# A change to a kernel

A Trainium2 kernel in raw Bass. Each change is traced through the code before it is run; then its result is given, and at the end why.

## The inputs

From the reference program:

~~~python
D_MODEL = 1024
BATCH = 1
SEQ = 256
DEPTH = 1
N_HEADS = 16
N_KV_GROUPS = 4
HEADS_PER_GROUP = N_HEADS // N_KV_GROUPS
D_QK = 96
D_V = 64
CMP_BLOCK = 32
CMP_STRIDE = 16
CMP_HIDDEN = 256
SLC_BLOCK = 64
SLC_TOPN = 16
SLC_QUERY_BLOCK = 64
WINDOW = 512
WIN_QUERY_BLOCK = 128
ATTN_SCALE = D_QK ** -0.5
FORCE_BONUS = 1e6
N_BUCKETS = 32
MAX_DISTANCE = 128
CONV_CHANNELS = D_MODEL
CONV_WIDTH = 31
PEER_HEADS = 8
PEER_NKEYS = 128
PEER_EXPERTS = PEER_NKEYS * PEER_NKEYS
PEER_DQ = 256
PEER_TOPK = 16
PEER_TOKEN_BLOCK = 128
Q_COLS = N_HEADS * D_QK
K_COLS = N_KV_GROUPS * D_QK
V_COLS = N_KV_GROUPS * D_V
NSA_GATE_COLS = 3 * N_HEADS
GLU_COLS = 2 * CONV_CHANNELS
MERGE_COLS = 2 * D_MODEL
IN_SPLITS = (Q_COLS, K_COLS, K_COLS, K_COLS, V_COLS, V_COLS, V_COLS, NSA_GATE_COLS, GLU_COLS, MERGE_COLS)
IN_COLS = sum(IN_SPLITS)
NORM_EPS = 1e-6
NEG_INF = -1e30
kernel_name = 'hybrid_nsa_conformer_peer_block'
~~~

The reference program's inputs, by name, type and shape:

~~~text
x: float32 [1, 256, 1024]
c: float32 [1, 1024]
w_ada: float32 [1, 1024, 6144]
b_ada: float32 [1, 6144]
g_pre_mix: float32 [1, 1024]
g_post_mix: float32 [1, 1024]
g_pre_ffn: float32 [1, 1024]
g_post_ffn: float32 [1, 1024]
rel_table: float32 [32, 16]
w_in: float32 [1, 1024, 7600]
cmp_w1k: float32 [1, 3072, 256]
cmp_w2k: float32 [1, 256, 96]
cmp_pos_k: float32 [1, 32, 96]
cmp_w1v: float32 [1, 2048, 256]
cmp_w2v: float32 [1, 256, 64]
cmp_pos_v: float32 [1, 32, 64]
w_attn_out: float32 [1, 1024, 1024]
conv_w: float32 [1, 31, 1, 1024]
conv_b: float32 [1, 1024]
conv_ln_g: float32 [1, 1024]
conv_ln_b: float32 [1, 1024]
w_conv_out: float32 [1, 1024, 1024]
w_out: float32 [1, 1024, 1024]
peer_wq: float32 [1, 1024, 2048]
peer_subkeys: float32 [1, 8, 2, 128, 128]
peer_u: float32 [1, 16384, 1024]
peer_v: float32 [1, 16384, 1024]
~~~

## The kernel

This version passes the check below. Parts that the changes do not touch are left out, as marked.

~~~python
from contextlib import ExitStack
import numpy as np
import concourse.bass as bass
from concourse import mybir
F32 = mybir.dt.float32
I32 = mybir.dt.int32
U32 = mybir.dt.uint32
ALU = mybir.AluOpType
ACT = mybir.ActivationFunctionType
AX = mybir.AxisListType.X
P = 128
D = 1024
DT = D // P
SEQ = 256
TT = SEQ // P
# ... lines 16 to 28 left out
BUCKETS = 32
MAXDIST = 128
TAPS = 31
PADT = TAPS - 1
PH = 8
NK = 128
TOPK = 16
NE = PH * TOPK
REV = 2 * SEQ - 1
COPIES = 16
EPS = 1e-6
NEG = -1e30
RING = 8
ROUND = 8
CH = 4
CPT = NE // CH
HU = 1
SEG = HU * TOPK // CH
UNITS = TT * CPT // SEG
CO_FIRST = 2
CO_UNITS = [(j, ks) for j in range(CO_FIRST, DT)
            for ks in ((range(0, 4), range(4, 8)) if j % 3 == 1 else (range(0, 3), range(3, 6), range(6, 8)))]
CO_END = {n: j for n, (j, ks) in enumerate(CO_UNITS) if DT - 1 in ks}
T_GLU, T_MERGE, T_QUAD, T_VC, T_V, T_CO, T_AO, T_OUT, T_WQ, TILES = 0, 16, 32, 53, 55, 63, 71, 79, 87, 103
BLK = P - DQK
EVACS = [1] * T_QUAD + [2] * (T_VC - T_QUAD) + [4] * (T_V - T_VC)
T_REV, T_W1 = 28, T_V
SOON, SLOTS, LATE = 12, 16, 84
ATTN_FREE, MERGED_FREE, OUT_FREE = 2, 6, 8
STEPS = [(m, (0,)) for m in range(6)]
for _m in (0, 2, 4):
    STEPS += [(_m, (1,)), (_m + 1, (1,)), (_m + 6, (0, 1)), (_m + 7, (0, 1))]
STEPS += [(m, (0, 1)) for m in range(12, 2 * PH)]
# ... lines 62 to 68 stand in the diff
NCOLS = C_CW + TAPS * DT
VHALF = (2 * GROUPS * DV + 3 * HEADS) // 2
def row_places():
    order, place, before, seen = list(range(SOON)), [], [], {}
    for n in range(TT * NE):
        if n == LATE:
            order = list(range(SOON, SLOTS)) + order
        s = order.pop(0)
        order.append(s)
        place.append(s)
        before.append(seen.get(s, (0, -1)))
        seen[s] = (before[n][0] + 1, n)
    return place, before
PLACE, BEFORE = row_places()
WQ_PLACES = (RING + DT, RING + DT + 1, 6, 7, RING + DT + 2, RING + DT + 3)
def tile_places():
    place, turn, prior, last = [], [], [], {}
    for n in range(TILES):
        m = n - T_WQ
        s = n % RING if n < T_OUT else RING + n - T_OUT if m < 0 else WQ_PLACES[m % 6]
        place.append(s)
        prior.append(last.get(s, -1))
        turn.append(turn[prior[n]] + 1 if s in last else 1)
        last[s] = n
    return place, turn, prior
SLOT, TURN, PRIOR = tile_places()
def used(n):
    return n + 1 if n < T_WQ else T_WQ + 1 + WQ_ORDER.index(n - T_WQ)
OUT_BANK = (2, 6)
MERGE_BANK = [4, 0, 1, 5] + [4, 5] * 2
MERGE_BANK_BEFORE = [max((q for q in range(n) if MERGE_BANK[q] == MERGE_BANK[n]), default=-1)
                     for n in range(TT * DT // 2)]
def landed(n):
    return 16 * (BEFORE[n][0] + 1)
def shares_of(c):
    return [(s, s + 1) for s in range(CH)] if c >= TT * CPT - LAST else [(0, CH)]
def shares_done(c):
    return c + (CH - 1) * max(0, c - (TT * CPT - LAST))
# ... lines 107 to 113 left out
    def link(self, ins):
        self.eng.wait_ge(self.sem, self.add(ins))
    def enter(self, i, per):
        self.base, self.per = self.n + self.k, per
        self.n, self.k = self.base + i * per, 0
    def leave(self, times):
        assert self.k == self.per, self.k
        self.n, self.k = self.base + self.per * times, 0
def build(nc, a, out):
    ctx = ExitStack()
    with ctx:
        def sb(name, shape, dt=F32):
            return ctx.enter_context(nc.sbuf_tensor(name, shape, dt))
        def sem(name):
            return ctx.enter_context(nc.semaphore(name))
        ring = sb("ring", [P, RING, D])
        arena = sb("arena", [P, 12, D])
        front = arena[:, 0:4, :].rearrange("p a b -> p (a b)")
        upad_ = front[:, 0:DT * (PADT + SEQ)]
        vcf = front[:, DT * (PADT + SEQ):DT * (PADT + SEQ) + GROUPS * SEQ]
        vcT = vcf.rearrange("p (g t) -> p g t", g=GROUPS)
        adaw = arena[:, 4:12, :]
        w1 = arena[:, 4:12, :].rearrange("p a b -> p (a b)").rearrange("p (l n) -> p l n", n=HID)
        x = sb("x", [P, TT, D])
        hT = sb("hT", [P, DT, SEQ])
        qk = sb("qk", [P, HEADS * SEQ + GROUPS * 3 * SEQ])
        qf = qk[:, 0:HEADS * SEQ]
        qT = qf.rearrange("p (h t) -> p h t", t=SEQ)
        kT_ = qk[:, HEADS * SEQ:]
        kT = kT_.rearrange("p (g b t) -> p g b t", g=GROUPS, b=3)
        subk = kT_[:, D:D + 2 * PH * NK].rearrange("p (m k) -> p m k", k=NK)
        V = sb("V", [P, TT, 2 * GROUPS * DV])
        gates = sb("gates", [P, TT, 3, HEADS])
# ... lines 147 to 163 stand in the diff
        h2T = qT[:, 4:12, :]
        xs = sc[:, 0:2048].rearrange("p (t d) -> p t d", t=TT)
        ohr = sc[0:BUCKETS + 1, 2048:2560]
        cact = sc[:, 3072:4096]
        kcA, kcB, vcAB = (sc[:, 1024 * i:1024 * i + 1024] for i in range(3))
        ssb = sc[:, :].rearrange("p (t m k) -> p t m k", t=TT, k=NK)
        pair = sb("pair", [P, 2 * D])
        S = pair[:, :].rearrange("p (u b t) -> p u b t", u=4, b=2)
        revsb = pair[0:HEADS, 0:512]
        junk = sc[:, 0:1024]
        tmp = pair[:, D:2 * D]
        squares = [junk, yf[:, 0:D]]
        PT = arena[:, 4:8, :].rearrange("p a b -> p (a b)").rearrange("p (u k t) -> p u k t", u=2, t=512)
        scaled = [sc[:, 1024:2048], sc[:, 1024:2048]]
        spare = sb("spare", [P, 2 * D])
        PcT = spare[:, 1024:2048].rearrange("p (u t) -> p u t", u=2)
        htok = spare[0:NCG, 0:512].rearrange("p (u n) -> p u n", u=2)
        tbc = spare[:, 512:512 + TT * HEADS * NCMP].rearrange("p (t h n) -> p t h n", t=TT, h=HEADS)
        rowat = [qk[:, 3 * D:5 * D], pair[:, :]]
        rowat += [ring[:, 2 * i:2 * i + 2, :].rearrange("p a b -> p (a b)") for i in range(3)]
        rowat += [hT[:, :, :].rearrange("p a b -> p (a b)")]
        rowat += [arena[:, 2 * i:2 * i + 2, :].rearrange("p a b -> p (a b)") for i in range(6)]
        rowat += [ring[:, 6:8, :].rearrange("p a b -> p (a b)"), spare[:, :], qk[:, 5 * D:7 * D], qk[:, 0:2 * D]]
        tile_at = [ring[:, i, :] for i in range(RING)]
        tile_at += [arena[:, i, :] for i in (8, 9, 10, 11, 4, 5, 6, 7)]
        tile_at += [spare[:, 0:D], spare[:, D:2 * D],
                    V[:, :, :].rearrange("p a b -> p (a b)"), yf[:, D:2 * D]]
        cols = sb("cols", [P, NCOLS])
        mod = sb("mod", [P, 48])
        modst = sb("modst", [P, 8])
        pre = sb("pre", [P, 2 * DT])
        scale1 = sb("scale1", [P, DT])
# ... lines 196 to 218 left out
        iota16 = sb("iota16", [P, TOPK])
# ... lines 220 to 226 left out
        EU = SEG * CH
        v16 = sb("v16", [P, 2 * HU, TOPK])
        i16 = sb("i16", [P, 2 * HU, TOPK], U32)
        i16f = sb("i16f", [P, 2 * HU, TOPK])
        t16 = sb("t16", [P, HU, TOPK])
        p16 = sb("p16", [P, EU], U32)
        block8 = sb("block8", [P, 64])
        pa = sb("pa", [P, 2, TOPK], U32)
        paf = sb("paf", [P, 2, TOPK])
        e12 = sb("e12", [P, 2, TOPK])
        idx = sb("idx", [P, TT * CPT, CH], I32)
        wgt = sb("wgt", [P, TT * CPT, CH])
        wsum = sb("wsum", [P, HU])
        dot = sb("dot", [P, DEEP, CH])
        gl = sb("gl", [P, DEEP, CH])
        cf = sb("cf", [P, DEEP, CH])
        diag = sig[:, 0:8, :].rearrange("p a b -> p (a b)").rearrange("p (u s c) -> p u s c", u=DEEP, s=CH)
# ... lines 244 to 253 left out
        ring_used, ada_used = sem("ring_used"), sem("ada_used")
# ... lines 255 to 270 left out
        v_chain, v_xs, v_hT, v_y, v_pos, v_sq, v_yn, v_zb = (
            sem(n) for n in ("v_chain", "v_xs", "v_hT", "v_y", "v_pos", "v_sq", "v_yn", "v_zb"))
# ... lines 273 to 293 left out
        def _(sp):
# ... lines 295 to 307 left out
            def load(n):
                if PRIOR[n] >= 0:
                    sp.wait_ge(ring_used, used(PRIOR[n]))
# ... lines 311 to 314 left out
                if n == T_WQ + 5:
                    sp.wait_ge(ring_used, T_WQ)
# ... lines 317 to 337 left out
        def _(g):
# ... lines 339 to 341 left out
            nc.gpsimd.memset(ones[:, :], 1.0 / D).then_inc(g_const, 1)
# ... lines 343 to 345 left out
            nc.gpsimd.iota(iota16[:, :], pattern=[[1, TOPK]], base=0, channel_multiplier=0,
# ... lines 347 to 379 left out
            for n in range(TT * NE):
                c, e = divmod(n, CH)
                if n == 0:
                    g.wait_ge(v_first, 1)
                elif n == 8:
                    g.wait_ge(v_idx, 1)
                elif n % (SEG * CH) == 0:
                    g.wait_ge(v_idx, n // (SEG * CH) + 1)
                if n == ATTN_FREE:
                    g.wait_ge(ring_used, T_OUT)
                if n == MERGED_FREE:
                    g.wait_ge(v_m, TT * DT // 2)
                if n == OUT_FREE:
                    g.wait_ge(ring_used, T_WQ)
                if n == LATE:
                    g.wait_ge(ring_used, TILES)
                    g.wait_ge(p_sc, len(STEPS))
# ... lines 397 to 404 left out
        def _(pe):
# ... lines 406 to 414 left out
            def column_tile(bank, tile, src, ready=None, count=lambda k: k + 1):
# ... lines 416 to 422 left out
                last.then_inc(ring_used, 1)
# ... lines 424 to 428 left out
            for k in range(DT):
# ... lines 430 to 434 left out
                last.then_inc(ring_used, 1)
# ... lines 436 to 440 left out
            def token_tile(k, tile, src, banks, width):
# ... lines 442 to 447 left out
                last.then_inc(ring_used, 1)
# ... lines 449 to 552 left out
            def attention_out_half(t, j):
# ... lines 554 to 562 left out
                last.then_inc(ring_used if t else p_ao, 1)
            def conv_pieces(n):
                j, ks = CO_UNITS[n] if n < len(CO_UNITS) else (DT, ())
                for k in ks:
# ... lines 567 to 571 left out
                    if k == DT - 1:
                        last.then_inc(ring_used, 1)
# ... lines 574 to 599 left out
            def out_part(t, k):
                tile = T_OUT + k
                pe.wait_ge(v_m, (t * DT + k) // 2 + 1)
                if t == 0:
                    pe.wait_ge(ring_in[SLOT[tile]], 16 * TURN[tile])
                for hf in range(2):
                    last = mm(pb[:, OUT_BANK[t] + hf, :], y[:, k, t * P:(t + 1) * P],
                              tile_at[SLOT[tile]][:, hf * 512:(hf + 1) * 512], start=(k == 0), stop=(k == DT - 1))
                return last
# ... lines 609 to 615 left out
            def expert_chunk(c):
                t, i = divmod(c, CPT)
                for e in range(CH):
                    n = c * CH + e
                    pe.wait_ge(row_in[PLACE[n]], landed(n))
                    pe.wait_ge(a_dg, n + 1)
                    for hf in range(2):
                        last = mm(pb[:, 4 + 2 * t + hf, :], diag[:, c % DEEP, e, :],
                                  rowat[PLACE[n]][:, D + hf * 512:D + (hf + 1) * 512],
                                  start=(i == 0 and e == 0), stop=False, skip_group_check=True)
                    last.then_inc(p_row_used, 1)
            def subkey_scores(i):
                m, ts = STEPS[i]
                pe.wait_ge(a_q, i + 1)
                if i >= 2:
                    pe.wait_ge(a_s, i - 1)
                for t in ts:
                    last = mm(pb[:, 2 + i % 2, t * NK:(t + 1) * NK], query[:, i % 4, t * P:(t + 1) * P],
                              subk[:, m, :], start=True, stop=True)
                last.then_inc(p_sc, 1)
            def query_columns(i):
                m, ts = STEPS[i]
                if i >= 2:
                    pe.wait_ge(a_q, i - 1)
                if len(ts) == TT:
                    column_tile(i % 2, T_WQ + m, h2T)
                    return
                pe.wait_ge(ring_in[SLOT[T_WQ + m]], 16 * TURN[T_WQ + m])
                for k in range(DT):
                    if k % 4 == 0:
                        pe.wait_ge(a_h2T, 2 * ts[0] + k // 4 + 1)
                    last = mm(pb[:, i % 2, 0:P], tile_at[SLOT[T_WQ + m]][:, k * P:(k + 1) * P],
                              h2T[:, k, ts[0] * P:(ts[0] + 1) * P], start=(k == 0), stop=(k == DT - 1))
                last.then_inc(ring_used if ts[0] else p_q, 1)
            pe.wait_ge(a_pt, NU)
            for k in range(DT):
                last = out_part(0, k)
            last.then_inc(p_out, 1)
            pe.wait_ge(a_o, 2 * GROUPS * TT)
            for j in range(4):
                attention_out_half(1, j)
            h2_transposes(0)
            pe.wait_ge(sub_in, 16)
            query_columns(0)
            query_columns(1)
            subkey_scores(0)
# ... lines 662 to 689 stand in the diff
            act.wait_ge(s_c, 16)
            fn(cact, cact, ACT.Silu).then_inc(a_c, 1)
            act.wait_ge(g_const, 4)
            fn(turned[:, :], eps[:, :], ACT.Sqrt).then_inc(a_turn, 1)
            act.wait_ge(s_x, 16)
            fn(xs[:, 0, :], x[:, 0, :], ACT.Square, accum_out=ss[:, 0:1]).then_inc(a_ss, 1)
            act.wait_ge(a_ss, TT)
            fn(std[:, 0:TT], ss[:, 0:TT], ACT.Sqrt, scale=1.0 / D, bias=eps[:, :]).then_inc(a_std, 1)
            for b in range(4):
                act.wait_ge(p_xT, b + 1)
                fn(y[:, 2 * b:2 * b + 2, :], pb[:, 4 + b, :].rearrange("p (a t) -> p a t", a=2),
                   ACT.Copy).then_inc(a_xh, 1)
            def evac(n, dst, func):
                act.wait_ge(ring_used, max(n + 1, ROUND))
                fn(dst, pb[:, n if n < ROUND else n % 4, 0:SEQ], func).then_inc(a_evac, 1)
            for n in range(T_MERGE):
                j = n // 2
                if n % 2 == 0:
                    evac(n, upad[:, j, PADT:PADT + SEQ], ACT.Copy)
                else:
                    evac(n, y[:, j, :], ACT.Sigmoid)
                if n == 13:
                    act.wait_ge(p_rev, 1)
                    fn(revsb, pb[0:HEADS, 4, :], ACT.Copy, scale=1.0 / SCALE).then_inc(a_rev, 1)
            for n in range(T_MERGE, T_QUAD):
                evac(n, sig[:, n - T_MERGE, :], ACT.Sigmoid)
            def head_columns(quad, i):
                if quad < GROUPS:
                    return qT[:, quad * REP + i, :]
                return kT[:, i, quad - GROUPS, :]
            for n in range(T_QUAD, T_VC):
                quad, i = divmod(n - T_QUAD, 3)
                act.wait_ge(ring_used, n + 1)
                fn(head_columns(quad, i)[0:DQK, :], pb[0:DQK, n % 4, 0:SEQ], ACT.Copy).then_inc(a_evac, 1)
                fn(head_columns(quad, 3)[i * BLK:(i + 1) * BLK, :], pb[DQK:P, n % 4, 0:SEQ], ACT.Copy).then_inc(a_evac, 1)
            for n in range(T_VC, T_V):
                act.wait_ge(ring_used, n + 1)
# ... lines 727 to 732 left out
            act.wait_ge(ring_used, T_CO)
# ... lines 734 to 798 left out
            def out_norm(t):
                if t:
                    act.wait_ge(ring_used, T_WQ)
# ... lines 802 to 806 left out
                fn(std[:, 2 + t:3 + t], ss[:, 2 + t:3 + t], ACT.Sqrt, scale=1.0 / D, bias=eps[:, :]).then_inc(a_std, 1)
            def ffn_norm(t):
# ... lines 809 to 811 left out
                fn(std[:, 4 + t:5 + t], ss[:, 4 + t:5 + t], ACT.Sqrt, scale=1.0 / D, bias=eps[:, :]).then_inc(a_std, 1)
# ... lines 813 to 819 left out
                fn(wgt[:, SEG * k:SEG * (k + 1), :], wgt[:, SEG * k:SEG * (k + 1), :], ACT.Exp).then_inc(a_wexp, 1)
            def gelu_next():
                fn(turned[:, :], eps[:, :], ACT.Gelu_apprx_tanh).then_inc(a_turn, 1)
            def coefficients(c):
                b = c % DEEP
                if c >= DEEP:
                    act.wait_ge(p_row_used, (c - DEEP + 1) * CH)
                for f, (lo, hi) in enumerate(shares_of(c)):
                    act.wait_ge(v_dot, c * CH + hi)
                    fn(gl[:, b, lo:hi], dot[:, b, lo:hi], ACT.Gelu_apprx_tanh).then_inc(a_gl, 1)
                    act.wait_ge(v_cf, shares_done(c) + f + 1)
                    for s in range(lo, hi):
                        fn(diag[:, b, s, :], ident[:, :], ACT.Copy, scale=cf[:, b, s:s + 1]).then_inc(a_dg, 1)
            def score_out(i):
                m, ts = STEPS[i]
                act.wait_ge(p_sc, i + 1)
                fn(ssb[:, ts[0]:ts[-1] + 1, m, :],
                   pb[:, 2 + i % 2, ts[0] * NK:(ts[-1] + 1) * NK].rearrange("p (t k) -> p t k", k=NK),
                   ACT.Copy).then_inc(a_s, 1)
            def query_out(i):
                m, ts = STEPS[i]
                if ts == (0,):
                    act.wait_ge(p_q, i + 1)
                else:
                    act.wait_ge(ring_used, used(T_WQ + m))
                fn(query[:, i % 4, ts[0] * P:(ts[-1] + 1) * P], pb[:, i % 2, 0:len(ts) * P], ACT.Copy).then_inc(a_q, 1)
            out_norm(0)
            ffn_norm(0)
            h2_out(0)
            query_out(0)
            query_out(1)
            score_out(0)
# ... lines 852 to 874 stand in the diff
                   accum_out=ss[:, 6 + t:7 + t]).then_inc(a_ss, 1)
                act.wait_ge(a_ss, 3 * TT + t + 1)
                fn(std[:, 6 + t:7 + t], ss[:, 6 + t:7 + t], ACT.Sqrt, scale=1.0 / D, bias=eps[:, :]).then_inc(a_std, 1)
            for c in range(1, TT * CPT):
                coefficients(c)
# ... lines 880 to 889 stand in the diff
            fn(turned[:, :], eps[:, :], ACT.Sqrt).then_inc(a_turn, 1)
            finish_tile(1)
        @block.vector
        def _(dve):
            V_ = nc.vector
            ch = Chain(dve, v_chain)
            def ada_part(i, landed, n, w=adaw):
                for s in range(8):
                    dve.wait_ge(landed[s], n * 16 + 16)
                    V_.tensor_tensor_reduce(out=w[:, s, :], in0=w[:, s, :], in1=cact, scale=1.0, scalar=0.0,
                                            op0=ALU.mult, op1=ALU.add, accum_out=modst[:, s:s + 1]
                                            ).then_inc(ada_used, 1)
                dve.wait_ge(ada_used, i * 8 + 8)
                ch.link(V_.tensor_tensor(mod[:, bass.ds(i * 8, 8)], modst[:, :], cols[:, bass.ds(i * 8 + C_BADA, 8)], ALU.add))
            dve.wait_ge(s_x, 16)
            V_.tensor_tensor_reduce(out=xs[:, 1, :], in0=x[:, 1, :], in1=x[:, 1, :], scale=1.0, scalar=0.0,
                                    op0=ALU.mult, op1=ALU.add, accum_out=ss[:, 1:2]).then_inc(a_ss, 1)
            dve.wait_ge(a_std, 1)
            ch.link(V_.reciprocal(rstd[:, 0:TT], std[:, 0:TT]))
            for t in range(TT):
                V_.tensor_scalar(xs[:, t, :], x[:, t, :], rstd[:, t:t + 1], None, ALU.mult).then_inc(v_xs, 1)
            dve.wait_ge(s_cols, 16)
            ch.link(V_.tensor_scalar(scale1[:, :], cols[:, C_BADA + DT:C_BADA + 2 * DT], 1.0, None, ALU.add))
            dve.wait_ge(a_c, 1)
            for k in range(DT):
                for half in range(2):
                    w = first_ada[2 * k + half]
                    dve.wait_ge(ada_in[half * DT + k], 16)
                    V_.tensor_tensor_reduce(out=w, in0=w, in1=cact, scale=1.0, scalar=0.0,
                                            op0=ALU.mult, op1=ALU.add, accum_out=pre[:, half * DT + k:half * DT + k + 1]
                                            ).then_inc(ada_used, 1)
                dve.wait_ge(ada_used, 2 * k + 2)
# ... lines 922 to 929 left out
            with dve.Fori(0, 2) as r:
# ... lines 931 to 937 left out
                for k in range(TAPS):
                    for jj in range(4):
# ... lines 940 to 950 left out
                        elif jj == 3:
# ... lines 952 to 991 left out
            def conv_merged(j):
                dve.wait_ge(ring_used, T_CO + j + 1)
# ... lines 994 to 1058 left out
            def merged(q):
                t, js = q // (DT // 2), slice(2 * (q % (DT // 2)), 2 * (q % (DT // 2)) + 2)
                if t:
                    dve.wait_ge(ring_used, T_AO + js.stop)
# ... lines 1063 to 1073 left out
                dve.wait_ge(a_ss, TT + 2 * t + 1)
                V_.tensor_tensor(scaled[t], pb[:, OUT_BANK[t]:OUT_BANK[t] + 2, :].rearrange("p a b -> p (a b)"), rows[0],
                                 ALU.mult).then_inc(v_sc, 1)
                dve.wait_ge(v_sc, 2 * t + 1)
                dve.wait_ge(a_std, 2 * t + 2)
                ch.link(V_.reciprocal(rstd[:, 2 + t:3 + t], std[:, 2 + t:3 + t]))
                V_.scalar_tensor_tensor(out=x[:, t, :], in0=scaled[t], scalar=rstd[:, 2 + t:3 + t], in1=x[:, t, :],
                                        op0=ALU.mult, op1=ALU.add).then_inc(v_x2, 1)
                dve.wait_ge(v_x2, t + 1)
                V_.tensor_tensor(scaled[t], x[:, t, :], rows[1], ALU.mult).then_inc(v_sc, 1)
                dve.wait_ge(v_sc, 2 * t + 2)
                dve.wait_ge(a_std, 2 * t + 3)
                ch.link(V_.reciprocal(rstd[:, 4 + t:5 + t], std[:, 4 + t:5 + t]))
                V_.scalar_tensor_tensor(out=h2[:, t, :], in0=scaled[t], scalar=rstd[:, 4 + t:5 + t], in1=rows[2],
                                        op0=ALU.mult, op1=ALU.add).then_inc(v_h2, 1)
                dve.wait_ge(v_h2, t + 1)
            dve.wait_ge(rows_in, 48)
            token_norms(0)
            merged(DT // 2)
            merged(DT // 2 + 1)
            def top16(n_rows, src, work, vals, idxs):
                for m in range(n_rows):
                    n = ch.add(V_.max(vals(m)[:, 0:8], src(m)))
                dve.wait_ge(v_chain, n)
                for m in range(n_rows):
                    ch.add(V_.max_index(idxs(m)[:, 0:8], vals(m)[:, 0:8], src(m)))
                    n = ch.add(V_.match_replace(work(m), vals(m)[:, 0:8], src(m), -3.0e38))
                dve.wait_ge(v_chain, n)
                for m in range(n_rows):
                    n = ch.add(V_.max(vals(m)[:, 8:16], work(m)))
                dve.wait_ge(v_chain, n)
                for m in range(n_rows):
                    n = ch.add(V_.max_index(idxs(m)[:, 8:16], vals(m)[:, 8:16], work(m)))
# ... lines 1107 to 1113 stand in the diff
                    top16(2 * HU, lambda m: ssb[:, t, 2 * HU * q + m, :], lambda m: swork[:, m, :],
                          lambda m: v16[:, m, :], lambda m: i16[:, m, :])
                if part == 1:
                    ch.add(V_.tensor_copy(i16f[:, :, :], i16[:, :, :]))
                    for h in range(HU):
                        n = ch.add(V_.tensor_tensor(cand[:, h, :].rearrange("p (a b) -> p a b", a=TOPK),
                                                    pair[:, h, 0, :].unsqueeze(2).broadcast_to((P, TOPK, TOPK)),
                                                    pair[:, h, 1, :].unsqueeze(1).broadcast_to((P, TOPK, TOPK)), ALU.add))
                    dve.wait_ge(v_chain, n)
                    top16(HU, lambda h: cand[:, h, :], lambda h: cwork[:, h, :], lambda h: t16[:, h, :],
                          lambda h: p16[:, h * TOPK:(h + 1) * TOPK])
                if part == 2:
                    ch.add(V_.tensor_single_scalar(pa[:, 0, :], p16[:, :], 4, ALU.logical_shift_right))
                    ch.link(V_.tensor_single_scalar(pa[:, 1, :], p16[:, :], TOPK - 1, ALU.bitwise_and))
                    ch.link(V_.tensor_copy(paf[:, :, :], pa[:, :, :]))
                    ch.link(V_.tensor_tensor(oneh, iota16[:, :].unsqueeze(1).unsqueeze(1).broadcast_to((P, 2, TOPK, TOPK)),
                                             paf[:, :, :].unsqueeze(3).broadcast_to((P, 2, TOPK, TOPK)), ALU.is_equal))
                    ch.link(V_.tensor_tensor(oneh, oneh, i16f[:, :, :].unsqueeze(2).broadcast_to((P, 2, TOPK, TOPK)),
                                             ALU.mult))
                    ch.link(V_.tensor_reduce(e12[:, :, :], oneh, AX, ALU.add))
                    V_.scalar_tensor_tensor(out=idx[:, SEG * k:SEG * (k + 1), :].rearrange("p a b -> p (a b)"),
                                            in0=e12[:, 0, :], scalar=float(NK), in1=e12[:, 1, :],
                                            op0=ALU.mult, op1=ALU.add).then_inc(v_idx, 1)
                    V_.tensor_tensor(weights(k), t16[:, :, :], t16[:, :, 0:1].broadcast_to((P, HU, TOPK)),
                                     ALU.subtract).then_inc(v_wsub, 1)
                    dve.wait_ge(v_wsub, k + 1)
            def weights(k):
                return wgt[:, SEG * k:SEG * (k + 1), :].rearrange("p a b -> p (a b)").rearrange(
                    "p (h k) -> p h k", h=HU)
            def softmax_sum(k):
                w = weights(k)
                dve.wait_ge(a_wexp, k + 1)
# ... lines 1146 to 1158 stand in the diff
                                                scalar=0.0, op0=ALU.mult, op1=ALU.add,
                                                accum_out=dot[:, c % DEEP, s:s + 1]).then_inc(v_dot, 1)
                    dve.wait_ge(a_gl, shares_done(c) + f + 1)
                    V_.tensor_tensor(cf[:, c % DEEP, lo:hi], gl[:, c % DEEP, lo:hi], wgt[:, c, lo:hi],
                                     ALU.mult).then_inc(v_cf, 1)
            sub = cands[0][:, 0, :].rearrange("p (a b) -> p a b", a=TOPK)[:, 0:8, 0:8]
            eights = onehs[0][:, :, 0:8, 0:8]
            def decode(lo, shift, mask, one, n, width):
                ps = slice(lo, lo + n)
                ch.add(V_.tensor_single_scalar(pa[:, 0, ps], p16[:, ps], shift, ALU.logical_shift_right))
                ch.link(V_.tensor_single_scalar(pa[:, 1, ps], p16[:, ps], mask, ALU.bitwise_and))
                ch.link(V_.tensor_copy(paf[:, :, ps], pa[:, :, ps]))
                ch.link(V_.tensor_tensor(one, iota16[:, 0:width].unsqueeze(1).unsqueeze(1).broadcast_to((P, 2, n, width)),
                                         paf[:, :, ps].unsqueeze(3).broadcast_to((P, 2, n, width)), ALU.is_equal))
                ch.link(V_.tensor_tensor(one, one, i16f[:, :, 0:width].unsqueeze(2).broadcast_to((P, 2, n, width)),
                                         ALU.mult))
                ch.link(V_.tensor_reduce(e12[:, :, ps], one, AX, ALU.add))
                V_.scalar_tensor_tensor(out=idx[:, 0:SEG, :].rearrange("p a b -> p (a b)")[:, ps],
                                        in0=e12[:, 0, ps], scalar=float(NK), in1=e12[:, 1, ps],
                                        op0=ALU.mult, op1=ALU.add).then_inc(v_idx if lo else v_first, 1)
            def first_unit():
                dve.wait_ge(a_s, max(SCORED[0][0:2 * HU]))
                for m in range(2):
                    n = ch.add(V_.max(v16[:, m, 0:8], ssb[:, 0, m, :]))
                dve.wait_ge(v_chain, n)
                n = ch.add(V_.tensor_tensor(sub, v16[:, 0, 0:8].unsqueeze(2).broadcast_to((P, 8, 8)),
                                            v16[:, 1, 0:8].unsqueeze(1).broadcast_to((P, 8, 8)), ALU.add))
                for m in range(2):
                    k = ch.add(V_.max_index(i16[:, m, 0:8], v16[:, m, 0:8], ssb[:, 0, m, :]))
                dve.wait_ge(v_chain, n)
                ch.link(V_.tensor_copy(block8[:, :].rearrange("p (a b) -> p a b", a=8), sub))
                ch.link(V_.max(t16[:, 0, 0:8], block8[:, :]))
                ch.add(V_.max_index(p16[:, 0:8], t16[:, 0, 0:8], block8[:, :]))
# ... lines 1192 to 1195 left out
                for m in range(2):
                    k = ch.add(V_.match_replace(sworks[0][:, m, :], v16[:, m, 0:8], ssb[:, 0, m, :], -3.0e38))
                dve.wait_ge(v_chain, k)
                for m in range(2):
                    k = ch.add(V_.max(v16[:, m, 8:16], sworks[0][:, m, :]))
                dve.wait_ge(v_chain, k)
                for m in range(2):
                    k = ch.add(V_.max_index(i16[:, m, 8:16], v16[:, m, 8:16], sworks[0][:, m, :]))
                whole = cands[0][:, 0, :].rearrange("p (a b) -> p a b", a=TOPK)
                ch.link(V_.tensor_tensor(whole, v16[:, 0, :].unsqueeze(2).broadcast_to((P, TOPK, TOPK)),
                                        v16[:, 1, :].unsqueeze(1).broadcast_to((P, TOPK, TOPK)), ALU.add))
                ch.link(V_.tensor_copy(i16f[:, :, 8:16], i16[:, :, 8:16]))
                ch.link(V_.tensor_copy(sub, block8[:, :].rearrange("p (a b) -> p a b", a=8)))
                ch.link(V_.max(t16[:, 0, 8:16], cands[0][:, 0, :]))
                ch.link(V_.max_index(p16[:, 8:16], t16[:, 0, 8:16], cands[0][:, 0, :]))
                decode(8, 4, TOPK - 1, onehs[0][:, :, 0:8, :], 8, TOPK)
                V_.tensor_tensor(weights(0), t16[:, :, :], t16[:, :, 0:1].broadcast_to((P, HU, TOPK)),
                                 ALU.subtract).then_inc(v_wsub, 1)
                dve.wait_ge(v_wsub, 1)
                dve.wait_ge(v_idx, 1)
            dve.wait_ge(g_const, 4)
            def finish_tile(t):
                dve.wait_ge(rows_in, 64)
                dve.wait_ge(a_ss, 3 * TT + t + 1)
                ch.link(V_.tensor_tensor(scaled[1], pb[:, 4 + 2 * t:6 + 2 * t, :].rearrange("p a b -> p (a b)"),
                                         rows[3], ALU.mult))
                dve.wait_ge(a_std, 6 + t)
                ch.link(V_.reciprocal(rstd[:, 6 + t:7 + t], std[:, 6 + t:7 + t]))
                for hf in range(2):
                    cs = slice(hf * 512, (hf + 1) * 512)
                    V_.scalar_tensor_tensor(out=x[:, t, cs], in0=scaled[1][:, cs], scalar=rstd[:, 6 + t:7 + t],
                                            in1=x[:, t, cs], op0=ALU.mult, op1=ALU.add).then_inc(v_out, 1)
                dve.wait_ge(v_out, 2 * (t + 1))
# ... lines 1229 to 1249 stand in the diff
            finish_tile(1)
def bucket(dist):
    exact = BUCKETS // 2
    nf = np.maximum(dist, 1).astype(np.float32)
    big = exact + (np.log(nf / np.float32(exact)) / np.float32(np.log(MAXDIST / exact)) * np.float32(BUCKETS - exact)).astype(np.int32)
    b = np.where(dist < exact, dist, np.minimum(big, BUCKETS - 1))
    return np.where(dist < 0, BUCKETS, b)
def onehot(dist):
    return (bucket(dist)[None] == np.arange(BUCKETS + 1).reshape((-1,) + (1,) * dist.ndim)).astype(np.float32)
def column_tiles(w, width):
    n = w.shape[1] // width
    t = np.zeros((n, P, DT, P), w.dtype)
    t[:, :, :, 0:width] = w.reshape(DT, P, n, width).transpose(2, 1, 0, 3)
    return t.reshape(n, P, D)
def rows128(v):
    return np.concatenate([v, np.zeros((P - v.shape[0],) + v.shape[1:], v.dtype)], axis=0)
def kernel(**inputs):
    import concourse.bacc as _bacc
    from concourse.bass_utils import run_bass_kernel_spmd as _run
    f = {n: np.ascontiguousarray(v) for n, v in inputs.items()}
    w_in = f["w_in"][0]
    sizes = [HEADS * DQK] + [GROUPS * DQK] * 3 + [GROUPS * DV] * 3 + [3 * HEADS, 2 * D, 2 * D]
    at = np.cumsum([0] + sizes)
    q, kc, ks, kw, vc, vs, vw, gn, glu, gm = (w_in[:, at[i]:at[i + 1]] for i in range(10))
    glu_t = column_tiles(glu, P)
    heads = [v[:, i * DQK:(i + 1) * DQK] for v, n in ((q, HEADS), (kc, GROUPS), (ks, GROUPS), (kw, GROUPS)) for i in range(n)]
    quads = [c for o in range(0, len(heads), 4) for i in range(3)
             for c in (heads[o + i], heads[o + 3][:, i * BLK:(i + 1) * BLK])]
    vtile = np.zeros((DT, P, D), w_in.dtype)
    vtile[:, :, 0:256] = vs.reshape(DT, P, 256)
    vtile[:, :, 256:512] = vw.reshape(DT, P, 256)
    vtile[:, :, 512:560] = gn.reshape(DT, P, 48)
    glu_t = glu_t.reshape(2, DT, P, D).transpose(1, 0, 2, 3).reshape(2 * DT, P, D)
    slabs = glu_t[0:8].reshape(8, P, DT, P).transpose(2, 1, 0, 3).reshape(DT, P, D)
    stream = [slabs, glu_t[8:], column_tiles(gm, P)]
    stream += [column_tiles(np.concatenate(quads, axis=1), P), column_tiles(vc, P)]
    stream += [vtile, column_tiles(f["w_conv_out"][0], P), column_tiles(f["w_attn_out"][0], P),
               f["w_out"][0].reshape(DT, P, D), column_tiles(f["peer_wq"][0], P)]
# ... lines 1288 to 1293 left out
    arrays = {
        "x": f["x"][0], "c": f["c"][0],
        "w_ada": f["w_ada"][0].T.reshape(48, P, D),
# ... lines 1297 to 1306 left out
        "subkeys": f["peer_subkeys"][0].reshape(2 * PH, NK, P).transpose(2, 0, 1),
# ... lines 1308 to 1315 left out
    o = nc.dram_tensor("out_y", (SEQ, D), F32, kind="ExternalOutput").ap()
    build(nc, aps, o)
    r = _run(nc, [feed], core_ids=[0])
    return r.results[0]["out_y"].reshape(1, SEQ, D)
~~~

## The check

Each version is built for the chip and then run in the instruction-level simulator with its race detector on. The run must end, and the outputs must be finite and agree with the reference within bounds. A version can fail by a data race, a semaphore race, a deadlock, NaN or inf, wrong values, a read of memory that it has not written, or a refusal by the build. The simulator fills memory that was never written with NaN and refuses most reads of bytes that still belong to an earlier tile.

## Change 1, to the kernel above

~~~diff
--- before.py
+++ after.py
@@ -62,7 +62,6 @@
 SCORED = [[1 + min(i for i, (mm, ts) in enumerate(STEPS) if mm == m and t in ts) for m in range(2 * PH)]
           for t in range(TT)]
 WQ_ORDER = [m for m, ts in STEPS if TT - 1 in ts]
-EARLY = 7
 DEEP = 4
 LAST = 3
 C_BADA, C_GPM, C_GOM, C_GPF, C_GOF, C_CB, C_LG, C_LB, C_CW = 0, 48, 56, 64, 72, 80, 88, 96, 104
@@ -147,17 +146,17 @@
         upad = upad_.rearrange("p (j t) -> p j t", j=DT)
         y = sb("y", [P, DT, SEQ])
         yf = y[:, :, :].rearrange("p a b -> p (a b)")
-        scratch = [front[:, 2304:2304 + D], yf[:, 0:D]]
-        sworks = [v[:, 0:256].rearrange("p (m k) -> p m k", k=NK) for v in scratch]
-        cands = [v[:, 256:512].rearrange("p (h c) -> p h c", h=HU) for v in scratch]
-        cworks = [v[:, 0:256].rearrange("p (h c) -> p h c", h=HU) for v in scratch]
-        onehs = [v[:, 512:512 + 2 * TOPK * TOPK].rearrange("p (u e c) -> p u e c", u=2, c=TOPK) for v in scratch]
         sig = sb("sig", [P, 2 * DT, SEQ])
         first_ada = [adaw[:, s, :] for s in range(8)] + [sig[:, 4 * s:4 * s + 4, :].rearrange("p a b -> p (a b)") for s in range(4)]
         first_ada += [arena[:, s, :] for s in range(4)]
         h2 = sig[:, 8:16, :].rearrange("p a b -> p (a b)").rearrange("p (t d) -> p t d", t=TT)
         tb = arena[:, 8:12, :].rearrange("p a b -> p (a b)").rearrange("p (h t) -> p h t", h=HEADS)
         sc = sb("sc", [P, 4096])
+        scratch = [sc[:, D:2 * D], yf[:, 0:D]]
+        sworks = [v[:, 0:256].rearrange("p (m k) -> p m k", k=NK) for v in scratch]
+        cands = [v[:, 256:512].rearrange("p (h c) -> p h c", h=HU) for v in scratch]
+        cworks = [v[:, 0:256].rearrange("p (h c) -> p h c", h=HU) for v in scratch]
+        onehs = [v[:, 512:512 + 2 * TOPK * TOPK].rearrange("p (u e c) -> p u e c", u=2, c=TOPK) for v in scratch]
         rows = [sc[:, 2 * D:3 * D], sc[:, 3 * D:4 * D], sig[:, 12:16, :].rearrange("p a b -> p (a b)"),
                 V[:, :, :].rearrange("p a b -> p (a b)")]
         query = qT[:, 0:4, :]
@@ -662,28 +661,28 @@
             subkey_scores(1)
             for j in range(4, DT):
                 attention_out_half(1, j)
-            for k in range(DT):
+            for k in range(4):
                 out_part(1, k).then_inc(ring_used, 1)
             query_columns(2)
             query_columns(3)
             subkey_scores(2)
             subkey_scores(3)
+            for k in range(4, DT):
+                out_part(1, k).then_inc(ring_used, 1)
+            query_columns(4)
             expert_chunk(0)
-            query_columns(4)
             query_columns(5)
             subkey_scores(4)
             subkey_scores(5)
             h2_transposes(1)
             pe.wait_ge(a_h2T, 4)
-            for i in range(6, EARLY):
-                query_columns(i)
-                subkey_scores(i)
+            query_columns(6)
             for c in range(1, TT * CPT):
                 expert_chunk(c)
-                if 1 < c and EARLY + c - 2 < len(STEPS):
-                    subkey_scores(EARLY + c - 2)
-                if EARLY + c - 1 < len(STEPS):
-                    query_columns(EARLY + c - 1)
+                if c + 5 < len(STEPS):
+                    subkey_scores(c + 5)
+                if c + 6 < len(STEPS):
+                    query_columns(c + 6)
         @block.scalar
         def _(act):
             fn = nc.scalar.activation
@@ -852,23 +851,20 @@
             score_out(1)
             unit_exp(0)
             gelu_next()
+            query_out(2)
+            query_out(3)
+            score_out(2)
+            score_out(3)
             coefficients(0)
             fn(turned[:, :], eps[:, :], ACT.Sqrt).then_inc(a_turn, 1)
             out_norm(1)
-            query_out(2)
-            query_out(3)
+            query_out(4)
             ffn_norm(1)
             gelu_next()
-            score_out(2)
-            score_out(3)
-            query_out(4)
             query_out(5)
             score_out(4)
             score_out(5)
             h2_out(1)
-            for i in range(6, EARLY):
-                query_out(i)
-                score_out(i)
             def finish_tile(t):
                 act.wait_ge(p_row_used, NE * (t + 1))
                 fn(junk, pb[:, 4 + 2 * t:6 + 2 * t, :].rearrange("p a b -> p (a b)"), ACT.Square,
@@ -880,10 +876,10 @@
                 if c % SEG == 2 and c // SEG + 1 < UNITS:
                     unit_exp(c // SEG + 1)
                     gelu_next()
-                if 2 < c and EARLY + c - 3 < len(STEPS):
-                    score_out(EARLY + c - 3)
-                if 1 < c and EARLY + c - 2 < len(STEPS):
-                    query_out(EARLY + c - 2)
+                if 1 < c and c + 4 < len(STEPS):
+                    score_out(c + 4)
+                if c + 5 < len(STEPS):
+                    query_out(c + 5)
                 if c == CPT + 2:
                     finish_tile(0)
                     gelu_next()
@@ -1107,7 +1103,7 @@
                 dve.wait_ge(v_chain, n)
             def retrieve(k, part):
                 t, q = divmod(k, CPT // SEG)
-                swork, cand, cwork, oneh = (v[min(k, 1)] for v in (sworks, cands, cworks, onehs))
+                swork, cand, cwork, oneh = (v[min(k // 2, 1)] for v in (sworks, cands, cworks, onehs))
                 pair = v16[:, :, :].rearrange("p (h c) k -> p h c k", c=2)
                 if part == 0:
                     dve.wait_ge(a_s, max(SCORED[t][2 * HU * q:2 * HU * (q + 1)]))
@@ -1146,13 +1142,15 @@
                 ch.link(V_.tensor_reduce(wsum[:, :], w, AX, ALU.add))
                 ch.link(V_.reciprocal(wsum[:, :], wsum[:, :]))
                 ch.link(V_.tensor_tensor(w, w, wsum[:, :].unsqueeze(2).broadcast_to((P, HU, TOPK)), ALU.mult))
-            def expert_dots(c):
+            def expert_dots(c, between=lambda s: None):
                 k, b = divmod(c, SEG)
                 if b == 0:
                     softmax_sum(k)
                 for f, (lo, hi) in enumerate(shares_of(c)):
                     for s in range(lo, hi):
                         n = c * CH + s
+                        if 0 < s < CH - 1:
+                            between(s)
                         u = rowat[PLACE[n]][:, 0:D]
                         dve.wait_ge(row_in[PLACE[n]], landed(n))
                         V_.tensor_tensor_reduce(out=u, in0=u, in1=h2[:, c // CPT, :], scale=1.0,
@@ -1229,21 +1227,13 @@
             first_unit()
             merged(DT - 2)
             merged(DT - 1)
-            expert_dots(0)
+            expert_dots(0, lambda s: retrieve(1, s - 1) if s else None)
+            retrieve(1, 2)
             token_norms(1)
-            retrieve(1, 0)
             for c in range(1, TT * CPT):
                 k, b = divmod(c, SEG)
                 expert_dots(c)
-                if c == 1:
-                    retrieve(1, 1)
-                    retrieve(1, 2)
-                elif c == 2:
-                    retrieve(2, 0)
-                    retrieve(2, 1)
-                elif c == 3:
-                    retrieve(2, 2)
-                elif b and k + 2 < UNITS:
+                if b and k + 2 < UNITS:
                     retrieve(k + 2, b - 1)
                 if c == CPT + 3:
                     finish_tile(0)
~~~

### Trace

1. The diff, in order.
- `EARLY = 7` is removed. It fed only PE and ACT step indices in the printed lines.
- `scratch[0]` moves from `front[:, 2304:3328]` to `sc[:, D:2 * D]`, and the views are defined after `sc`.
- PE: out_part(1) is split 4+4 around query_columns(2,3) and subkey_scores(2,3). query_columns(4) precedes expert_chunk(0). subkey_scores(6) moves behind expert_chunk(1). Banks 0-7; ring_used, p_q, p_sc.
- ACT: query_out(2,3) and score_out(2,3) move before coefficients(0), and query_out(4) before ffn_norm(1). Steps from 6 on move into the loop.
- DVE: retrieve picks its scratch by `min(k // 2, 1)`. expert_dots gains `between`. Unit 1 is retrieved inside and just after expert_dots(0). Unit 2 falls to the general branch.

2. Constants. CPT = 32, 64 chunks, SEG = 4, UNITS = 16. STEPS has 6 + 12 + 4 = 22 entries: i=0..5 are m=0..5 on t=0; i=6,7 are m=0,1 on t=1; i=8,9 are m=6,7; 12,13 are m=8,9; 16,17 are m=10,11; 18..21 are m=12..15.

3. Can DVE and ACT deadlock in chunk 0? expert_dots(0) has one share (0,4). s=0 is plain, s=1 calls retrieve(1,0), s=2 calls retrieve(1,1), s=3 is plain. retrieve(1,0) waits on a_s for SCORED[0][2:4] = 3,4, so a_s >= 4. ACT issues score_out(2), score_out(3) before coefficients(0), which is the first place it needs v_dot = 4. They need p_sc 3 and 4. PE reaches those after out_part(1,0..3), whose last wait is v_m >= (8+3)//2+1 = 6. merged(4) and merged(5) run before first_unit, so v_m = 6 needs nothing from chunk 0. The cycle does not exist.

4. PE then waits v_m 7 and 8 in out_part(1,4..7). merged(6) and merged(7) follow first_unit, which needs a_s 2 from score_out(1), ahead of the moved lines. Then query_columns(4) waits a_q >= 3, and expert_chunk(0) waits a_dg 1..4 from coefficients(0). The rows of chunk 0 need at most ring_used T_OUT = 79, reached by the attention halves. Tile T_WQ+5 waits ring_used T_WQ = 87, reached before query_columns(5). Lines 311 to 314 of the load are not shown; tiles T_WQ+2 and +3 have shown priors 78 and 71, both used before out_part(1).

5. After chunk 0, ACT does out_norm(1) on ring_used 87, then query_out(4) on p_q 5, which PE gives before expert_chunk(0). ffn_norm(1) depends on token_norms(1), which DVE reaches after a_gl 1 and retrieve(1,2). query_out(5) follows, subkey_scores(5) waits a_q 6, then h2_transposes(1) and h2_out(1). All of these progress.

6. Loop, PE against ACT.
- c=1: PE runs expert_chunk(1), subkey_scores(6) waiting a_q 7, query_columns(7) waiting a_q 6. ACT runs coefficients(1), which needs no PE work since c < DEEP, then query_out(6), giving a_q 7.
- c=2: ACT runs score_out(6), then query_out(7). PE's subkey_scores(7) waits a_q 8 and a_s 6.
- General c: subkey_scores(c+5) waits a_s >= c+4, which score_out(c+3) supplied in ACT trip c-1. query_columns(c+6) waits a_q >= c+5, from trip c-1 also. score_out(c+4) and query_out(c+5) need PE trip c-1.
- End: c=15 gives query_columns(21), c=16 subkey_scores(21). ACT takes query_out(21) at c=16 and score_out(21) at c=17. All 22 steps are met once.

7. Are query slots overwritten too early? query_out(i) writes slot i%4, last read by subkey_scores(i-4). ACT has passed score_out(i-4), which waited p_sc. For i=4 score_out(0) precedes; for i=6 score_out(2); in the loop query_out(c+5) needs score_out(c+1), and c+4 is done.

8. PSUM. The half-open out_part(1) group sits in banks 6,7. query_columns(2,3) writes 0,1 and subkey_scores(2,3) writes 2,3, so no `first_mm` clears bits of 6,7; the Trainium skill's PSUM page limits the zero region to the written bank. Now merged(6), merged(7) may overlap query_columns(2,3). Their MERGE_BANK entries are 4 and 5, so the banks differ. expert_chunk(0) starts banks 4,5 after out_part(1,7) saw v_m 8. Query banks wait a_q >= i-1 and score banks wait a_s >= i-1. The banks of h2_transposes are not printed, but its PE predecessor is still subkey_scores(5), and ACT's work before h2_out(1) still ends with score_out(5).

9. Does the new scratch collide in sc? sc[1024:2048] is ssb t=0, m=8..15, and also `scaled`. The first score written there is step 12, ACT trip 8. From token_norms(0) on, users before then are DVE only in the printed lines: token_norms(0), closed by its v_h2 wait; first_unit; retrieve(1); token_norms(1). Engine order alone would not make a same-engine read-after-write safe, as the Trainium skill's VectorE page warns, so the waits matter. top16 ends with `dve.wait_ge(v_chain, n)`, the one-hot operations are all `ch.link`, and retrieve(1,2) ends on v_wsub. token_norms(1) can therefore overwrite the area. Junk is sc[0:1024], disjoint from it.

10. Are scores 2,3 (sc[256:512]) clobbered between score_out and retrieve(1,0)? out_norm(1) could touch `squares`; its lines are not shown. Either entry is harmless to these scores: retrieve(1,0) finishes reading them before v_dot 4, and ACT reaches out_norm(1) only after coefficients(0). rows[0], rows[1] at sc[2048:4096] are t=1 scores, first written by score_out(6) in trip 2, after h2_out(1) and so after token_norms(1).

11. yf[0:D] is y k=0..3, read by out_part(1,0..3), and is squares[1]. Its first scratch use is retrieve(2,0) at c=1, after token_norms(1) waited a_std for the norms. Unit 1, which now runs while out_part(1) may be unfinished, uses index 0 through `min(k // 2, 1)`. That closes the most plausible race.

12. Small tiles. Before retrieve(1,*) overwrites v16, i16, t16 and p16, first_unit has waited v_wsub 1 and v_idx 1. idx and wgt writes go to columns 4:8, disjoint from unit 0 in use by ACT and by the gathers. v_idx reaches 2 for n=16. retrieve(2,*) falls at c=1,2,3 through `b - 1`; a_s 6 comes from score_out(5). retrieve(3,0) at c=5 needs a_s 10, from score_out(9) in ACT trip 5. retrieve(4,0) at c=9 needs 14, from trip 9; retrieve(5,0) at c=13 needs 18, from trip 13. ACT reaches each after coefficients that DVE has already served. unit_exp(2) at c=6 needs v_wsub 3, given at c=3.

13. Row slots: rowat[7] no longer shares bytes with scratch. Diag writes in sig[0:8] need v_dot, which follows merged(7). There is no new operand kind, and `sc` exists before its views.

14. Weighing: no fault is found. The riskiest new access is retrieve(1,0) inside expert_dots(0), both for progress and for its sc bytes. It is closed by score_out(3) preceding coefficients(0) and by the chain waits before token_norms(1). Residual doubt lies in unprinted lines of merged, the norms and h2_transposes. The forecast is a pass.

Verdict before the run: it passes the check (chance of passing: 86 in 100).

### Result

The version passed the check. It also gave the right result on a Trainium2 chip.

## Why change 1 passed

A near version failed with a data race:

~~~text
RaceCondition: Single-core race (core 0)
WRITE(arena) without proper synchronization with prior op WRITE(arena) that updates row_in7 to 16, but this WRITE only waited on row_in7 >= 0. The prior op is SDMA packets on SWDGE queue 0 (qPoolDynamic) engines 0,1,2,3,4,5,6,7,8,9,10,11,12,13,14,15 (#61 on engine 0).
Prior Instruction I-423 :  PL DMACopy out=[dt.float32@arena_set+2048:[[12288, 128], [1, 2048]]] in=[dt.float32@in_peer_uv_set:[[2048, 16384], [1, 2048]], dt.int32@idx_set+7:[[256, 128], [1, 1]], R[Pool_last_index_421]] queue=qPoolDynamic mode=Copy oob_is_err=True cce_op=AluOpType.bypass single_packet=False ant_dge_precooked=False  update:S[row_in7]+=16
[cut]
~~~

From that version to this one:

~~~diff
--- before.py
+++ after.py
@@ -147,9 +147,4 @@
         y = sb("y", [P, DT, SEQ])
         yf = y[:, :, :].rearrange("p a b -> p (a b)")
-        scratch = [front[:, 2304:2304 + D], yf[:, 0:D]]
-        sworks = [v[:, 0:256].rearrange("p (m k) -> p m k", k=NK) for v in scratch]
-        cands = [v[:, 256:512].rearrange("p (h c) -> p h c", h=HU) for v in scratch]
-        cworks = [v[:, 0:256].rearrange("p (h c) -> p h c", h=HU) for v in scratch]
-        onehs = [v[:, 512:512 + 2 * TOPK * TOPK].rearrange("p (u e c) -> p u e c", u=2, c=TOPK) for v in scratch]
         sig = sb("sig", [P, 2 * DT, SEQ])
         first_ada = [adaw[:, s, :] for s in range(8)] + [sig[:, 4 * s:4 * s + 4, :].rearrange("p a b -> p (a b)") for s in range(4)]
@@ -158,4 +153,9 @@
         tb = arena[:, 8:12, :].rearrange("p a b -> p (a b)").rearrange("p (h t) -> p h t", h=HEADS)
         sc = sb("sc", [P, 4096])
+        scratch = [sc[:, D:2 * D], yf[:, 0:D]]
+        sworks = [v[:, 0:256].rearrange("p (m k) -> p m k", k=NK) for v in scratch]
+        cands = [v[:, 256:512].rearrange("p (h c) -> p h c", h=HU) for v in scratch]
+        cworks = [v[:, 0:256].rearrange("p (h c) -> p h c", h=HU) for v in scratch]
+        onehs = [v[:, 512:512 + 2 * TOPK * TOPK].rearrange("p (u e c) -> p u e c", u=2, c=TOPK) for v in scratch]
         rows = [sc[:, 2 * D:3 * D], sc[:, 3 * D:4 * D], sig[:, 12:16, :].rearrange("p a b -> p (a b)"),
                 V[:, :, :].rearrange("p a b -> p (a b)")]
~~~

The easiest place to break was the move of unit 1's retrieval between the dots of chunk 0. The new `min(k // 2, 1)` gives it `scratch[0]` instead of `yf[:, 0:D]`. In the near version `scratch[0]` was `front[:, 2304:2304 + D]`, elements 2304 to 3327 of `arena`. The message's gather writes `arena_set+2048` for 2048 elements, takes `idx_set+7` and updates `row_in7`: it is n = 7 into `rowat[7]`, elements 2048 to 4095, which covers that scratch. The racing write is likely the vector engine's first scratch write in `retrieve(1, 0)`. The message does not name it, but reports a wait of only `row_in7 >= 0`.

In the earlier passing kernel the same arena scratch served only `first_unit()`. `if n == MERGED_FREE:` makes the Pool queue wait for `v_m` 8 before rows 6 and 7, and `merged(DT - 2)` and `merged(DT - 1)` follow `first_unit()`. Unit 1 used `yf`. With retrieval inside `expert_dots(0, ...)`, that gate is already open.

`scratch = [sc[:, D:2 * D], yf[:, 0:D]]` removes the overlap, since no `rowat` entry lies in `sc`. The deciding rule, from code and message: a buffer handed to a gather may be written again only once the writer is ordered after that gather's completion, as by a wait on that row's semaphore.

The trace in hindsight. Step 13 holds the decisive fact, "rowat[7] no longer shares bytes with scratch", but only as one line; it never says that `v_m` 8 opens row 7 before unit 1 runs. Steps 9 and 10 close the new `sc` risk, with t = 0 scores 8 to 15 first written by `score_out(12)` in trip 8. Step 11 is thin: `a_s` 4 already puts `out_part(1, 0..3)`, the readers of `yf[:, 0:D]`, before unit 1; the remaining sharer is `squares[1]`, whose use is not printed. Steps 4, 8 and 10 touch left-out lines (loads, `h2_transposes`, `out_norm`). The pass settles those doubts for the simulator, and the chip gave the right result.

To carry over. When work that uses a scratch view is moved later, compare the view's byte range with every gather destination, and check whether the gate that held those gathers back has already opened at the new place.
